# A change to a kernel

A Trainium2 kernel in raw Bass. Each change is traced through the code before it is run; then its result is given, and at the end why.

## The inputs

From the reference program:

~~~python
D_MODEL = 1024
BATCH = 1
SEQ = 512
DEPTH = 2
DEC_BATCH = 1
DEC_SEQ = 32
PAST_LEN = 256
CHUNK = 64
NORM_EPS = 1e-6
A_HEADS = 4
A_DK = 128
A_DV = 128
A_W = A_HEADS * A_DV
A_COLS = 4 * A_W + 2 * A_HEADS
FORGET_BIAS_LO = 3.0
FORGET_BIAS_HI = 6.0
B_HEADS = 8
B_KV = 2
B_GROUP = B_HEADS // B_KV
B_HD = 64
B_W = B_HEADS * B_HD
B_COLS = B_W + 2 * B_KV * B_HD
WINDOW = 128
WIN_CHUNKS = WINDOW // CHUNK
NUM_BUCKETS = 32
REL_MAX_DIST = 256
C_HEADS = 8
C_HD = 64
C_W = C_HEADS * C_HD
C_DECAY_LORA = 64
C_AAA_LORA = 64
C_GATE_LORA = 128
C_COLS = 3 * C_W + C_DECAY_LORA + C_AAA_LORA + C_GATE_LORA
GN_EPS = 64e-5
N_BRANCH = 3
IN_COLS = A_COLS + B_COLS + C_COLS + N_BRANCH * D_MODEL
D_FF = -(-8 * D_MODEL // (3 * 256)) * 256
kernel_name = 'hybrid_streaming_encoder_step'
~~~

The reference program's inputs, by name, type and shape:

~~~text
x_prompt: float32 [1, 512, 1024]
x_sample: float32 [1, 32, 1024]
cache_swa_k: float32 [2, 1, 128, 2, 64]
cache_swa_v: float32 [2, 1, 128, 2, 64]
state_mlstm_c: float32 [2, 1, 4, 128, 128]
state_mlstm_n: float32 [2, 1, 4, 128]
state_mlstm_m: float32 [2, 1, 4]
state_rwkv_s: float32 [2, 1, 8, 64, 64]
state_rwkv_shift: float32 [2, 1, 1, 1792]
w_in: float32 [2, 1024, 7688]
norm_mix_pre: float32 [2, 1024]
norm_mix_post: float32 [2, 1024]
norm_ffn_pre: float32 [2, 1024]
norm_ffn_post: float32 [2, 1024]
a_gate_bias: float32 [2, 8]
a_norm: float32 [2, 512]
rel_bias: float32 [32, 8]
b_sinks: float32 [2, 8]
c_mu: float32 [2, 1792]
c_w0: float32 [2, 512]
c_w_w2: float32 [2, 64, 512]
c_a0: float32 [2, 512]
c_w_a2: float32 [2, 64, 512]
c_w_g2: float32 [2, 128, 512]
c_k_k: float32 [2, 512]
c_k_a: float32 [2, 512]
c_r_k: float32 [2, 512]
c_gn_g: float32 [2, 512]
c_gn_b: float32 [2, 512]
w_branch_a: float32 [2, 512, 1024]
w_branch_b: float32 [2, 512, 1024]
w_branch_c: float32 [2, 512, 1024]
w_out: float32 [2, 1024, 1024]
w_ffn_in: float32 [2, 1024, 5632]
w_ffn_out: float32 [2, 2816, 1024]
~~~

## The kernel

This version passes the check below. Parts that the changes do not touch are left out, as marked.

~~~python
import math
from contextlib import ExitStack
import numpy as np
import concourse.bass as bass
from concourse import mybir
P = 128
D = 1024
TP, TS = 512, 32
T = TP + TS
DEPTH = 2
KD = D // P
A_H, A_W = 4, 512
A_COLS = 4 * A_W + 2 * A_H
B_W, B_HD = 512, 64
B_COLS = 768
C_W, C_H = 512, 8
C_COLS = 1792
CT = C_COLS // P
OFF_B = A_COLS
OFF_C = A_COLS + B_COLS
OFF_G = OFF_C + C_COLS
D_FF = 2816
KF = D_FF // P
WINDOW = 128
CHUNK = 64
NORM_EPS, GN_EPS = 1e-6, 64e-5
HALF = T // 2
SPLIT_C = 256
CW = TP + 1 + TS
# ... lines 30 to 36 stand in the diff
PARAM_ROWS = [("norm_mix_pre", KD), ("norm_mix_post", KD), ("norm_ffn_pre", KD), ("norm_ffn_post", KD),
              ("c_mu", CT), ("state_rwkv_shift", CT), ("a_norm", 4), ("c_w0", 4), ("c_a0", 4), ("c_k_k", 4),
              ("c_k_a", 4), ("c_r_k", 4), ("c_gn_g", 4), ("c_gn_b", 4)]
PARAM_AT, _n = {}, 0
for _name, _rows in PARAM_ROWS:
    PARAM_AT[_name] = _n
    _n += _rows
NPARAM = _n
def group(g):
    return (P, P * g) if g < 4 else (TS, TP)
def shape_constants():
    c = {}
    v = np.zeros((P, 8))
    v[:, 0] = NORM_EPS
    v[:, 1] = GN_EPS
    v[:, 2] = 10 * math.log(2)
    v[:, 3] = 1.0
    c["scalars"] = v
    c["ident"] = np.eye(P)
    c["ones"] = np.ones((P, P))
    c["headones"] = np.kron(np.eye(2), np.ones((64, 64)))
# ... lines 58 to 74 left out
    at, cols, parts = {}, 0, []
    for k, x in c.items():
        at[k] = (cols, x.shape[1])
        cols += x.shape[1]
# ... lines 79 to 90 left out
class Count:
    def __init__(self, sem):
        self.sem, self.value, self.seen = sem, 0, {}
    def inc(self, ins, n=1):
        ins.then_inc(self.sem, n)
        self.value += n
    def wait_next(self, eng, who, n=1):
        self.seen[who] = self.seen.get(who, 0) + n
        eng.wait_ge(self.sem, self.seen[who])
class Lane:
    def __init__(self, eng, chain):
        self.eng, self.chain = eng, chain
    def __call__(self, ins, count=None):
        c = count or self.chain
        c.inc(ins)
        self.eng.wait_ge(c.sem, c.value)
class Bank:
# ... lines 108 to 119 left out
    def filled(self, ins, reader, mark=None):
        self.full[reader].inc(ins)
# ... lines 122 to 130 left out
def weave(items, fillers):
    total = sum(WEIGHT.get(i[0], 1.0) for i in items)
    out, used, at = [], 0, 0.0
    for item in items:
        out.append(item)
        at += WEIGHT.get(item[0], 1.0)
        upto = min(len(fillers), int(at * len(fillers) / total + 1e-6))
        out += fillers[used:upto]
        used = upto
# ... lines 140 to 143 left out
def make_plan():
    plan = [("load_x",)]
    for l in range(DEPTH):
        plan += [("norm_pre", l, 0)]
        plan += [("cols_a", l, 0), ("cols_a", l, 1), ("norm_late", l, 0, 3), ("cols_a", l, 2), ("norm_late", l, 3, 6)]
        plan += [("cols_a", l, 16), ("norm_late", l, 6, 8), ("cols_a", l, 3), ("cols_a", l, 4)]
        plan += [("load_late",)] if l == 0 else []
        plan += [("a_rows", l), ("cols_a", l, 5), ("cols_a", l, 6), ("a_rows_exp", l), ("cols_a", l, 7), ("a_rows_put", l)]
        plan += [("cols_a", l, 8), ("a_rows_get", l), ("bias_put", l), ("cols_a", l, 9), ("a_tokens", l), ("cols_a", l, 10)]
        plan += [("cols_a", l, 11), ("bias_get", l), ("cols_a", l, 12), ("a_log", l, 0), ("cols_a", l, 13)]
        more = [("cols_a", l, j) for j in (14, 15)] + [("cols_b", l, j) for j in range(6)]
# ... lines 155 to 180 left out
        products = []
        for b, m in GATES[:2 * KD]:
            products += [("gate", l, b, m), ("branch", l, b, m)]
        products = products[1:]
        plan += weave(c, products)
# ... lines 186 to 199 left out
GEMMS = {"cols_c": "act", "cols_a": "act", "cols_b": "act", "gate": "act", "branch": "dve", "mix": "act",
# ... lines 201 to 204 left out
def early(s):
    return s[0] == "cols_a" and s[2] in EARLY
def third(s):
    return s[0] == "cols_a" and s[2] == 2 or s[0] == "ffn_gate" and s[2] == 1
# ... lines 209 to 212 left out
def build(nc, a, o):
# ... lines 214 to 222 left out
    rows_dram = nc.dram_tensor("a_rows_kept", (2, A_H, T), F32, kind="Internal").ap()
# ... lines 224 to 226 left out
    def region(nbytes):
        at = base[0]
        base[0] += (nbytes + 63) // 64 * 64
        assert base[0] <= limit, (base[0], limit)
        return at
    def place(name, shape, at, dt=F32):
        n = 4 * int(np.prod(shape[1:]))
        assert at + n <= limit, (name, at + n, limit)
        return nc.alloc_sbuf_tensor_at(name, shape, dt, offset=at)
    def fixed(name, shape, dt=F32):
        return place(name, shape, region(4 * int(np.prod(shape[1:]))), dt)
    cst = fixed("consts", [P, NCONST])
    prm = fixed("params", [P, DEPTH, NPARAM])
    half_w0a0 = fixed("half_w0a0", [P, DEPTH, 8])
    bias_p = fixed("bias_prompt", [P, 4, KEYS])
    bias_s = fixed("bias_sample", [P, 2, KEYS_S])
    lora_at = region(4 * 1024)
    lora = place("lora", [P, 1024], lora_at)
    rstd_c = place("rstd_cols", [P, T], lora_at)
    ffn_t0 = place("ffn_tanh_even", [P, T], lora_at)
    sinks = fixed("sinks", [P, 8])
    gate_bias = fixed("gate_bias", [P, 1])
    m_init = fixed("m_init", [P, 1])
    shift_out = fixed("shift_out", [P, 2 * CT])
    stats = fixed("stats", [P, 64])
    shift_rows = fixed("shift_rows", [2 * CT, P])
    half_an = fixed("half_a_norm", [P, DEPTH, 4])
    mixers_at = region(4 * (2 * P + 2 * 4 * 64))
    kcache = place("b_k_cache", [P, P], mixers_at)
    vcache = place("b_v_cache", [P, P], mixers_at + 4 * P)
    s_nat = place("c_state_natural", [P, 4, 64], mixers_at + 4 * 2 * P)
    s_out = place("c_state_out", [P, 4, 64], mixers_at + 4 * (2 * P + 4 * 64))
    rstd_f = place("rstd_ffn", [P, T], mixers_at)
    x_at = region(4 * KD * T)
    x = place("x", [P, KD, T], x_at)
# ... lines 262 to 270 stand in the diff
    a_work = (craw_at + 4 * 2 * (CW + 1) + 63) // 64 * 64
    acols_at = (limit - 4 * 16 * T) // 64 * 64
    cc = place("c_cols", [P, CT, CW], cc_at)
    c_low = place("c_out_low", [P, 4, CW], cc_at, F32R)
    c_high = place("c_out_high", [P, 4, T], (cc_at + 4 * 4 * CW + 31) // 32 * 32, F32R)
    craw = place("c_raw", [P, 2, CW + 1], craw_at)
    acols = place("a_cols", [P, 16, T], acols_at)
    AK, AV, AO, AQ = 0, 4, 8, 12
    def worker(start):
        at = [start]
        def w(name, shape, dt=F32):
            t = place(name, shape, at[0], dt)
            at[0] += (4 * int(np.prod(shape[1:])) + 31) // 32 * 32
            return t
        w.end = lambda: at[0]
        return w
    w = worker(x_at)
    bq = w("b_queries", [P, 4 * T])
    bkv = w("b_keys_values", [P, 2, T])
    sc_even = w("b_scores_even", [P, 4, KEYS])
    kout = w("b_k_out", [P, 2, P])
    assert w.end() <= x_at + 4 * KD * T
    merged = place("merged", [P, KD, T], x_at)
# ... lines 294 to 322 left out
    gate_c = place("gate_tanh_c", [P, KD, T], a_rb_at)
# ... lines 324 to 332 left out
    sc_odd = place("b_scores_odd", [P, 4, KEYS], g_all_at)
    pt0 = place("b_probsT_first", [P, 512], a_work)
    pt1 = place("b_probsT_second", [P, 512], a_work + 4 * 4 * T)
    n_out = place("a_n_out", [8, P], a_work + 4 * 5 * T)
# ... lines 337 to 352 left out
    squares = place("squares", [P, KD, T], acols_at)
    mixed = place("mixed", [P, KD, T], acols_at + 4 * KD * T)
    rstd = place("rstd", [P, T], a_work)
# ... lines 356 to 360 left out
    ffn_y = place("ffn_y", [P, KD, T], xnh_at)
    sq2 = place("squares_ffn", [P, KD, T], xnh_at + 4 * KD * T)
# ... lines 363 to 372 left out
    y_tok = place("y_tokens", [P, 5, D], arena)
    a_low = place("a_out_low", [P, 4, T], acols_at + 4 * AQ * T, F32R)
    a_high_at = ((a_rb_at + 4 * (2 * 1024 + 2 * 512) + 31) // 32 * 32, (rest + 4 * 4 * T + 31) // 32 * 32)
    assert a_high_at[0] + 4 * 2 * T <= bh_at and a_high_at[1] + 4 * 2 * T <= acols_at + 4 * AQ * T
    a_high_two = [place(f"a_out_high{i}", [P, 2, T], at_, F32R) for i, at_ in enumerate(a_high_at)]
# ... lines 378 to 382 left out
    with ctx:
# ... lines 384 to 395 left out
        landed = [count(f"weights_landed{i}") for i in range(NRAW)]
        high_ready, low_ready = count("w_high_ready"), count("w_low_ready")
        vec_ready = count("w_split_by_dve")
        products = count("products_done")
        emptied = {r: count(f"products_emptied_by_{r}") for r in ("act", "dve")}
        xn_part, xh_ready, xl_ready = count("xn_ready"), count("xn_high_ready"), count("xn_low_ready")
        sq_ready = count("squares_ready")
        chains = {e: count(f"{e}_steps") for e in ("act", "dve", "pe", "pool")}
        ld_const, ld_sample, ld_prm, ld_layer = (count(n) for n in ("consts_in", "x_sample_in", "params_in", "layer_in"))
        ld_prm0 = count("first_params_in")
        ld_first = count("first_consts_in")
        ld_tile = [count(f"x_tile_in{t}") for t in range(4)]
        bias_out, bias_in = count("bias_written"), count("bias_read")
        stored = count("outputs_stored")
        flows = {}
        def flow(name):
            if name not in flows:
                flows[name] = count(name)
            return flows[name]
        units = [s for s in plan if s[0] in GEMMS]
# ... lines 416 to 426 stand in the diff
                if plan[i - 1][0] == "norm_pre":
                    at_ = plan[i - 1]
                ahead[at_] = list(range(made, max(made, upto)))
                made = max(made, upto)
        by_vec = [n for i, s in enumerate(plan) if s[0] == "norm_post" for n in ahead[s]]
        low_no, vec_no = {}, {n: i + 1 for i, n in enumerate(by_vec)}
        for n in range(len(split_units)):
            if n not in vec_no:
                low_no[n] = len(low_no) + 1
        def wait_low(eng, n, half=1):
            if n in vec_no:
                eng.wait_ge(vec_ready.sem, vec_no[n])
            else:
                eng.wait_ge(low_ready.sem, 2 * low_no[n] - 1 + half)
        def half_blocks(s):
            nk = nk_of(s)
            return [slice(0, nk // 2), slice(nk // 2, nk)]
        tiles, reads, held, turn_of = {}, {"act": 0, "dve": 0}, {}, 0
        for s in units:
            key = s[:3] if s[0] == "ffn_out" else s
            if key not in tiles:
                r = reader_of(s)
                reads[r] += 1
                pair = 2 if third(s) else turn_of % 2
                tiles[key] = (pair, r, reads[r], held.get(pair) if pair < 2 else None)
                held[pair] = (r, reads[r])
                turn_of += pair < 2
        def unit_parts(s):
            kind, l = s[0], s[1]
            def cols(src, c0, n=P, m0=0, rows=None):
                v = src[l] if rows is None else src[l, rows[0]:rows[1]]
                nk = v.shape[0] // P
                return ((slice(0, P), slice(0, nk), slice(m0, m0 + n)),
                        v[:, c0:c0 + n].rearrange("(k p) m -> p k m", p=P))
            if kind == "cols_c":
                return [cols(a["w_in"], OFF_C + s[2] * P)]
            if kind == "cols_a":
                if s[2] < 16:
                    return [cols(a["w_in"], s[2] * P)]
                return [cols(a["w_in"], 4 * A_W, A_H, 0), cols(a["w_in"], 4 * A_W + A_H, A_H, 32)]
            if kind == "cols_b":
                if s[2] < 4:
                    return [cols(a["w_in"], OFF_B + s[2] * 64, 64, 0), cols(a["w_in"], OFF_B + 256 + s[2] * 64, 64, 64)]
                return [cols(a["w_in"], OFF_B + s[2] * P)]
            if kind == "gate":
                return [cols(a["w_in"], OFF_G + s[2] * D + s[3] * P)]
            if kind == "branch":
                c0 = s[3] * P
                if s[2] == 1:
                    v = a["w_branch_b"][l].rearrange("(v m d) n -> v d m n", v=2, d=64)
                    return [((slice(64 * i, 64 * i + 64), slice(0, 4), slice(0, P)), v[i, :, :, c0:c0 + P])
                            for i in range(2)]
                return [cols(a["w_branch_a" if s[2] == 0 else "w_branch_c"], c0)]
            if kind == "mix":
                return [cols(a["w_out"], s[2] * P)]
            if kind == "ffn_gate":
                return [cols(a["w_ffn_in"], s[2] * P)]
            if kind == "ffn_up":
                return [cols(a["w_ffn_in"], D_FF + s[2] * P)]
            k0 = 8 * s[3]
            return [cols(a["w_ffn_out"], s[2] * P, rows=(k0 * P, min(k0 + 8, KF) * P))]
        landed_at = {}
        tot = [0] * NRAW
        for i, s in enumerate(units):
            tot[i % NRAW] += 16 * len(unit_parts(s))
            landed_at[s] = (i % NRAW, tot[i % NRAW])
        def nk_of(s):
            return 4 if s[0] == "branch" else (min(8, KF - 8 * s[3]) if s[0] == "ffn_out" else 8)
# ... lines 495 to 498 left out
        def norm_base(l, w_):
            return KD * (4 * l + w_)
# ... lines 501 to 514 left out
        def _(pe):
            def mm(out, lhsT, rhs, start=True, stop=True):
                return pe.matmul(out, lhsT, rhs, start=start, stop=stop, skip_group_check=True)
            def order_after(ins):
                chains["pe"].inc(ins)
                pe.wait_ge(chains["pe"].sem, chains["pe"].value)
            done_k = {}
            def gemm(s, rh=None, rl=None, rhs=None, first=True, last=True, cut=HALF, wait_k=False, k0=0, nk=8, steps=8):
                ks = range(done_k.get(s, 0), min(nk, done_k.get(s, 0) + steps))
# ... lines 524 to 527 left out
                pair, reader, turn, earlier = tiles[key]
                if s in split_no:
                    slot = split_no[s] % NSPLIT
                    if ks[0] == 0:
                        wait_low(pe, split_no[s], 0)
                else:
                    at, value = landed_at[s]
                    slot = unit_no[s] % NRAW
                    if ks[0] == 0:
                        pe.wait_ge(landed[at].sem, value)
                if first and ks[0] == 0:
                    if earlier:
                        pe.wait_ge(emptied[earlier[0]].sem, earlier[1])
                    if pair == 2:
                        for b in (2, 3):
                            bank[b].claim(pe)
                            bank[b].also = (emptied[reader].sem, turn)
                for k in ks:
                    if s in split_no and k == nk // 2:
                        wait_low(pe, split_no[s])
                    if wait_k:
# ... lines 549 to 555 stand in the diff
                        pieces = [(0, 0, 0, cut), (1, 0, cut, T - cut)]
                        for b, to, at, n in pieces:
                            last_mm = mm(gp[:, 2 * pair + b, to:to + n], wt, act_[:, at:at + n],
                                         start=first and k == 0 and i == 0 and to == 0,
                                         stop=last and k == nk - 1 and i == len(passes) - 1)
                if ks[-1] == nk - 1:
                    products.inc(last_mm)
            unit_at = [0]
            def product(s, steps=8):
                kind = s[0]
                if kind == "branch":
                    l, b, m = s[1:]
                    if b == 0:
                        gemm(s, rh=a_high, rl=a_low, nk=4, steps=steps)
                    elif b == 1:
                        gemm(s, rhs=[bh[:, k, :] for k in range(4)], nk=4, steps=steps)
                    else:
                        gemm(s, rh=c_high, rl=c_low, nk=4, steps=steps)
                else:
                    hi, lo = (uh, ul) if early(s) else (xh, xl)
                    gemm(s, rh=hi, rl=lo, cut=SPLIT_C if kind == "cols_c" or (kind == "cols_b" and s[2] < 4) else HALF,
                         wait_k=s in steps_of, steps=steps)
            def fillable(s):
                return (s[0] in ("cols_b", "cols_c", "gate") or (s[0] == "cols_a" and 12 <= s[2] < 16)
                        or (s[0] == "branch" and s[2] < 2 and s[3] > 0))
            def fill(steps, on=True):
                u = unit_at[0]
                while steps > 0 and u < len(units) and u < unit_at[0] + 1 + on and fillable(units[u]):
                    s = units[u]
# ... lines 585 to 589 left out
            def norm_pre(l, w_):
                pair = units[unit_at[0]:unit_at[0] + 2]
# ... lines 592 to 594 left out
                for k in range(KD):
                    for s in pair:
                        product(s, 1)
                    pe.wait_ge(sq_ready.sem, norm_base(l, w_) + k + 1)
# ... lines 599 to 603 left out
                if w_ == 0:
                    steps_of.add(("cols_a", l, 5))
            def post_sums(l, w_):
                src = squares if w_ == 1 else sq2
# ... lines 608 to 612 left out
            def norm_post(l, w_):
                src = squares if w_ == 1 else sq2
                pe.wait_ge(sq_ready.sem, norm_base(l, w_) + KD)
# ... lines 616 to 820 left out
            def a_chunk(l, g):
                n, at = group(g)
                if g == 0:
                    pe.wait_ge(emptied["act"].sem, tiles[("cols_a", l, 11)][2])
                    pe.wait_ge(emptied["dve"].sem, tiles[("cols_a", l, EARLY[-1])][2])
# ... lines 826 to 885 left out
            def b_shape(c):
                if c == 8:
                    return TS, 2, TP, KEYS_S, P, TS
                nk = CHUNK * min(3, c + 1)
                return CHUNK, 4, CHUNK * c, nk, min(nk, P), max(nk - P, 0)
            def b_scores(l, c):
                n, nt, at, nk, first_n, second_n = b_shape(c)
                keys = ks[:, :] if c == 8 else bkv[:, 0, at + CHUNK - nk:at + CHUNK]
# ... lines 894 to 898 left out
                for i in range(per):
                    for v in range(2):
                        r = slice(64 * v, 64 * v + 64)
                        last = mm(mp[v][:, i * nk:(i + 1) * nk], bq[r, 4 * at + i * P:4 * at + (i + 1) * P], keys[r, :])
                        if i == per - 1:
                            bank[v].filled(last, "dve")
            def b_out(l, c):
                n, nt, at, nk, first_n, second_n = b_shape(c)
# ... lines 907 to 922 left out
                for part in range(2 if second_n else 1):
                    for v in range(2):
                        r = slice(64 * v, 64 * v + 64)
                        w_ = per * P
                        start = at + CHUNK - nk
# ... lines 928 to 932 left out
                        probs = (pt0[0:first_n, v * w_:(v + 1) * w_], pt1[0:second_n, v * w_:(v + 1) * w_])[part]
                        last = mm(mp[2][r, 0:w_], vals, probs, start=part == 0, stop=part == 1 or not second_n)
# ... lines 935 to 948 left out
            for s in plan:
# ... lines 950 to 960 left out
                elif kind in ("cols_c", "cols_a", "cols_b", "gate", "ffn_gate", "ffn_up", "branch"):
# ... lines 962 to 971 left out
                elif kind == "mix":
                    if s[2] == KD - 1:
                        gemm(s, rh=xh, rl=xl, steps=6)
                        post_sums(s[1], 1)
                    gemm(s, rh=xh, rl=xl, wait_k=s[2] == 0)
                elif kind == "ffn_out":
                    l, m, q = s[1:]
                    if m == 0:
                        flow("hidden").wait_next(pe, "pe", nk_of(s))
                    if m == KD - 1 and q == 2:
                        gemm(s, rh=hid_h, rl=hid_l, k0=8 * q, nk=nk_of(s), first=False, steps=3)
                        post_sums(l, 3)
                    gemm(s, rh=hid_h, rl=hid_l, k0=8 * q, nk=nk_of(s), first=q == 0, last=q == 2)
# ... lines 985 to 1000 left out
        def _(act):
# ... lines 1002 to 1004 left out
            def split_high(n):
                s = split_units[n]
                if n >= NSPLIT:
                    act.wait_ge(products.sem, unit_no[split_units[n - NSPLIT]] + 1)
                at, value = landed_at[s]
                act.wait_ge(landed[at].sem, value)
                for ks_ in half_blocks(s):
                    high_ready.inc(fn(wh[:, n % NSPLIT, ks_], wraw[:, unit_no[s] % NRAW, ks_], ACT.Copy))
            def product_done(s):
                act.wait_ge(products.sem, unit_no[s] + 1)
                return tiles[s[:3] if s[0] == "ffn_out" else s][0]
            def load_x():
                for name, rows in PARAM_ROWS:
                    ld_prm0.inc(act.dma_start(prm_rows[PARAM_AT[name]:PARAM_AT[name] + rows, 0, :], param_source(0, name)), 16)
                for t in range(4):
                    bank[3].read(act, "act")
                    step(fn(x[:, 4:8, t * P:(t + 1) * P], mp[3][:].rearrange("p (k n) -> p k n", n=P), ACT.Copy),
                         bank[3].empty["act"])
                bank[1].read(act, "act")
                step(fn(prm[:, 0, :], mp[1][:, 0:NPARAM], ACT.Copy), bank[1].empty["act"])
                flow("x_even").wait_next(act, "act")
            def load_late():
                bank[2].read(act, "act")
                step(fn(prm[:, 1, :], mp[2][:, 0:NPARAM], ACT.Copy), bank[2].empty["act"])
            def log_table():
                step(fn(stats[0:1, 56:57], C("scalars", 3, 1)[0:1], ACT.Ln))
            def factor(dst):
                for b in range(2):
                    bank[b].read(act, "act")
                    step(fn(dst[:, b * HALF:(b + 1) * HALF], mp[b][:, 0:HALF], ACT.Ln, scale=1.0 / D,
                            bias=C("scalars", 0, 1)), bank[b].empty["act"])
                step(fn(dst[:], dst[:], ACT.Exp, scale=-0.5), flow("rstd"))
            def norm_pre(l, w_):
                g0 = PARAM_AT["norm_mix_pre" if w_ == 0 else "norm_ffn_pre"]
                hi = uh if w_ == 0 else xh
                for k in range(KD):
                    if l or w_:
# ... lines 1042 to 1048 stand in the diff
                if w_ == 2:
                    act.wait_ge(flow("c_state_stored").sem, 32 * (l + 1))
                factor(rstd_c if w_ == 0 else rstd_f)
            def norm_late(l, k0, k1):
                for k in range(k0, k1):
                    xn_part.wait_next(act, "act")
                    xh_ready.inc(fn(xh[:, k, :], squares[:, k, :], ACT.Copy))
            def cols_c(s):
                l, j = s[1:]
                i = l * CT + j
                pair = product_done(s)
                if i >= 2:
                    act.wait_ge(flow("c_col").sem, i - 1)
                step(fn(craw[:, j % 2, 1:1 + TP].rearrange("p (b n) -> p b n", b=2),
                        gp[:, 2 * pair:2 * pair + 2, 0:SPLIT_C], ACT.Copy))
                step(fn(craw[:, j % 2, TP + 2:TP + 2 + TS], gp[:, 2 * pair + 1, SPLIT_C:SPLIT_C + TS], ACT.Copy),
                     emptied["act"])
                at = PARAM_AT["state_rwkv_shift"] + j
                step(fn(craw[:, j % 2, TP + 1:TP + 2], prm[:, l, at:at + 1], ACT.Copy), flow("c_raw"))
            def c_shift_out(l):
                bank[0].read(act, "act")
# ... lines 1070 to 1150 left out
            def cols_a(s):
# ... lines 1152 to 1216 left out
            def b_exps(l, c):
                nt = 2 if c == 8 else 4
                nk = KEYS_S if c == 8 else CHUNK * min(3, c + 1)
                sc, s0 = scores[c % 2], 24 * (c % 2)
                flow("b_max").wait_next(act, "act")
                for t in range(nt):
                    step(fn(sc[:, t, 0:nk], sc[:, t, 0:nk], ACT.Exp, bias=stats[:, s0 + 4 + t:s0 + 5 + t],
                            accum_out=stats[:, s0 + 12 + t:s0 + 13 + t]))
                step(fn(stats[:, s0 + 8:s0 + 8 + nt], stats[:, s0 + 8:s0 + 8 + nt], ACT.Exp), flow("b_exp"))
            def b_out(l, c):
                n, nt, at = (TS, 2, TP) if c == 8 else (CHUNK, 4, CHUNK * c)
                nk = KEYS_S if c == 8 else CHUNK * min(3, c + 1)
                bank[2].read(act, "act")
                step(fn(pt0[0:min(nk, P), 0:nt * P], mp[2][0:min(nk, P), 0:nt * P], ACT.Copy), bank[2].empty["act"])
# ... lines 1231 to 1245 left out
            def merge_high(k):
                flow("merged").wait_next(act, "act")
                xh_ready.inc(fn(xh[:, k, :], merged[:, k, :], ACT.Copy, scale=0.5))
            def merge_split(l):
                merge_high(KD - 1)
            for s in plan:
# ... lines 1252 to 1264 left out
                elif kind == "cols_a":
                    if not early(s):
                        cols_a(s)
# ... lines 1268 to 1271 left out
                elif kind == "mix":
                    pair = product_done(s)
                    sq_ready.inc(fn(halves(squares[:, s[2], :]), pair_view(pair), ACT.Square))
# ... lines 1275 to 1284 left out
                elif kind == "ffn_out":
                    if s[3] == 2:
                        pair = product_done(s)
                        sq_ready.inc(fn(halves(sq2[:, s[2], :]), pair_view(pair), ACT.Square))
# ... lines 1289 to 1320 left out
                for n in ahead.get(s, ()) if kind != "norm_post" else ():
                    split_high(n)
        @block.vector
        def _(dve):
            step = Lane(dve, chains["dve"])
            tt, stt, ts = dve.tensor_tensor, dve.scalar_tensor_tensor, dve.tensor_scalar
            MUL, ADD, SUB, MAX, MIN = ALU.mult, ALU.add, ALU.subtract, ALU.max, ALU.min
            def product_done(s):
                dve.wait_ge(products.sem, unit_no[s] + 1)
# ... lines 1330 to 1349 left out
            def step_low(l, w_, k):
                g0 = PARAM_AT["norm_mix_pre" if w_ == 0 else "norm_ffn_pre"]
                hi, lo = (uh, ul) if w_ == 0 else (xh, xl)
                dve.wait_ge(xh_ready.sem, split_base(l, 0 if w_ == 0 else 3) + k + 1)
                step(stt(out=lo[:, k, :], in0=x[:, k, :], scalar=prm[:, l, g0 + k:g0 + k + 1], in1=hi[:, k, :].bitcast(F32),
                         op0=MUL, op1=SUB), xl_ready)
            def norm_pre(l, w_):
                if l == 0 and w_ == 0:
                    for k in range(KD):
                        step_low(l, w_, k)
                else:
                    step_low(l, w_, KD - 1)
            def norm_late(l, k0, k1):
                g0 = PARAM_AT["norm_mix_pre"]
                def low(k):
                    dve.wait_ge(xh_ready.sem, split_base(l, 1) + k + 1)
                    step(tt(xl[:, k, :], squares[:, k, :], xh[:, k, :].bitcast(F32), SUB), xl_ready)
                for k in range(k0, k1):
                    step(stt(out=squares[:, k, :], in0=x[:, k, :], scalar=prm[:, l, g0 + k:g0 + k + 1], in1=rstd_c[:],
                             op0=MUL, op1=MUL), xn_part)
                    if k > k0:
                        low(k - 1)
                low(k1 - 1)
            def split_both(n):
                s = split_units[n]
# ... lines 1375 to 1384 stand in the diff
                after = (l, 2) if w_ == 1 else (l + 1, 0)
                for n in ahead[("norm_post", l, w_)]:
                    split_both(n)
                flow("rstd").wait_next(dve, "dve")
                if w_ == 1:
                    dve.wait_ge(flow("x_back").sem, 16 * (l + 1))
                def scaled(k):
                    step(stt(out=tmp[:, k, :], in0=src[:, k, :], scalar=prm[:, l, g0 + k:g0 + k + 1], in1=rstd[:],
                             op0=MUL, op1=MUL))
                scaled(0)
                for k in range(KD):
                    step(tt(x[:, k, :], x[:, k, :], tmp[:, k, :], ADD), flow("x_new"))
                    if k + 1 < KD:
                        scaled(k + 1)
                        if after[0] < DEPTH:
                            step_low(*after, k)
            def cols_a(s):
                l, j = s[1:]
                if j == EARLY[0]:
                    flow("rstd").wait_next(dve, "dve")
                pair = product_done(s)
# ... lines 1406 to 1413 left out
            def cols_c(s):
# ... lines 1415 to 1418 left out
                raw, d = craw[:, j % 2, :], cc[:, j, :]
                step(dve.tensor_copy(view(shift_out[:], [[CT, 2]], j), view(raw, [[TS + 1, 2]], TP)),
                     flow("shift_cols") if j == CT - 1 else None)
                step(tt(d, raw[:, 0:CW], raw[:, 1:CW + 1], SUB))
                mu = PARAM_AT["c_mu"] + j
                step(stt(out=cc[:, j, :], in0=d, scalar=prm[:, l, mu:mu + 1], in1=raw[:, 1:CW + 1], op0=MUL, op1=ADD),
                     flow("c_col"))
            C1 = -0.5 * math.exp(-0.5)
            def c_prep(l, g):
# ... lines 1428 to 1446 left out
                step(tt(f4(decay_log), f4(cum), f4(decay_log), SUB), flow("c_cum"))
# ... lines 1448 to 1480 left out
            def c_gram(l, g):
# ... lines 1482 to 1491 left out
                for r in rows:
# ... lines 1493 to 1495 left out
                    step(tt(it_, eye, it_, SUB))
# ... lines 1497 to 1506 left out
            def c_level(l, g, k):
# ... lines 1508 to 1514 left out
                for b, dst in ((3, inv), (2, invT)):
# ... lines 1516 to 1518 left out
                    for r in rows:
                        d = dst[r, 0:ni, 0:L]
                        step(tt(d, d, by_head(b, r), SUB), bank[b].empty["dve"] if r is rows[-1] else None)
# ... lines 1522 to 1554 left out
            def c_out_low(f):
                flow("c_out_high").wait_next(dve, "dve")
                step(tt(c_low[:, f, 0:T], cc[:, f, 0:T], c_high[:, f, 0:T].bitcast(F32), SUB), flow("c_h") if f == 3 else None)
# ... lines 1558 to 1575 left out
            def a_rows(l):
# ... lines 1577 to 1581 left out
                step(tt(r_lf[q, :], r_in[q, :], r_wk[q, :], SUB))
# ... lines 1583 to 1587 left out
                step(tt(r_g[q, :], r_f[q, :], r_m[q, :], SUB))
                step(dve.memset(rows3[0:68, :], 0.0))
                step(tt(rows3[q, :], r_li[q, :], r_f[q, :], SUB))
# ... lines 1591 to 1600 left out
            def a_tokens(l):
                dve.wait_ge(products.sem, unit_no[("cols_a", l, EARLY[-1])] + 1)
# ... lines 1603 to 1608 left out
            def a_log(l, g):
                n, at = group(g)
                if g == 0:
                    dve.wait_ge(flow("a_spread").sem, 32 * (l + 1))
                    flow("a_cols_t").wait_next(dve, "dve")
                    dve.wait_ge(emptied["act"].sem, tiles[("cols_a", l, 11)][2])
# ... lines 1615 to 1650 left out
            def a_scale(l):
# ... lines 1652 to 1655 left out
                dve.wait_ge(emptied["act"].sem, tiles[("cols_a", l, 15)][2])
# ... lines 1657 to 1666 left out
            def a_out_low(l):
                for h in range(4):
                    flow("a_out_high").wait_next(dve, "dve")
                    step(tt(a_low[:, h, :], acols[:, AQ + h, :], a_high[:, h].bitcast(F32), SUB), flow("a_h") if h == 3 else None)
# ... lines 1671 to 1679 left out
            def b_scores(l, c):
                nt, nk = b_shape(c)
# ... lines 1682 to 1688 left out
                for v in range(2):
                    bank[v].read(dve, "dve")
                    bias = bias_s[:, v:v + 1, :] if c == 8 else bias_p[:, 2 * v:2 * v + 2, KEYS - nk:KEYS]
                    step(stt(out=sc[:, per * v:per * v + per, 0:nk], in0=mp[v][:, 0:per * nk].rearrange("p (i k) -> p i k", k=nk),
                             scalar=B_HD ** -0.5, in1=bias, op0=MUL, op1=ADD), bank[v].empty["dve"])
                sink = sinks[:, 4:4 + nt] if c == 8 else sinks[:, 0:nt]
                step(dve.tensor_reduce(col(0), sc[:, 0:nt, 0:nk], AX.X, MAX))
                step(tt(col(0), col(0), sink, MAX))
                step(tt(col(2), sink, col(0), SUB))
                step(ts(col(1), col(0), -1.0, None, MUL), flow("b_max"))
            def b_normalise(c):
                nt, nk = b_shape(c)
# ... lines 1701 to 1705 left out
                step(tt(sc[:, 0:nt, 0:nk], sc[:, 0:nt, 0:nk], view(stats[:], [[1, nt], [0, nk]], s0 + 20), MUL),
                     flow("b_probs"))
            def b_out(l, c):
                nt, nk = b_shape(c)
                if nk > P:
                    bank[3].read(dve, "dve")
                    step(dve.tensor_copy(pt1[0:nk - P, 0:nt * P], mp[3][0:nk - P, 0:nt * P]), bank[3].empty["dve"])
# ... lines 1713 to 1728 left out
            def merge_low(l, k):
                dve.wait_ge(xh_ready.sem, split_base(l, 2) + k + 1)
                step(stt(out=xl[:, k, :], in0=merged[:, k, :], scalar=0.5, in1=xh[:, k, :].bitcast(F32),
                         op0=MUL, op1=SUB), xl_ready)
            def hidden_low(j):
                flow("hidden_high").wait_next(dve, "dve")
                step(tt(hid_l[:, j, :], ffn_p[:, j % 2, :], hid_h[:, j, :].bitcast(F32), SUB), flow("hidden"))
            for s in plan:
# ... lines 1737 to 1747 left out
                elif early(s):
                    cols_a(s)
# ... lines 1750 to 1777 left out
                elif kind == "mix" or (kind == "ffn_out" and s[3] == 2):
                    sq, m, w_ = (squares, s[2], 1) if kind == "mix" else (sq2, s[2], 3)
                    if 0 < m < KD - 1:
                        dve.wait_ge(sq_ready.sem, norm_base(l, w_) + m + 1)
                        step(tt(sq[:, 0, :], sq[:, 0, :], sq[:, m, :], ADD), flow("squares_added") if m == KD - 2 else None)
                elif kind in ("cols_a", "cols_b", "gate", "ffn_out", "store_y", "a_rows_exp", "c_state_out",
                              "c_rsqrt", "a_rows_put", "a_rows_get", "bias_put", "bias_get",
                              "a_state_out", "a_state_put", "b_put", "c_shift_put", "c_state_put"):
                    pass
                else:
                    {"c_prep": c_prep, "c_gram": c_gram, "c_level": c_level, "c_chain": c_chain, "c_finish": c_finish,
                     "c_scale": c_scale, "c_keys": c_keys, "c_scaled": c_scaled, "a_norm": a_norm,
                     "c_gate_in": c_gate_in, "c_variance": c_variance,
                     "a_chunk_out": a_chunk_out, "a_out": a_out, "a_scale": a_scale,
                     "a_rows": a_rows, "a_chunk": a_chunk, "a_tokens": a_tokens, "a_out_split": a_out_low, "a_log": a_log, "b_values": b_values, "b_scores": b_scores,
                     "b_out": b_out}[kind](*s[1:])
        @block.sync
        def _(sp):
            with nc.allow_non_contiguous_dma(reason="small vectors"):
                def put(c, dst, src):
                    c.inc(sp.dma_start(dst, src), 16)
                put(ld_first, cst[:, 0:FIRST], consts_dram[:, 0:FIRST])
                for t in range(4):
# ... lines 1801 to 1811 stand in the diff
                        free_raw(u - NRAW)
# ... lines 1813 to 1818 stand in the diff
                for name, rows in PARAM_ROWS:
                    put(ld_prm, prm_rows[PARAM_AT[name]:PARAM_AT[name] + rows, 1, :], param_source(1, name))
                put(ld_const, cst[:, FIRST:], consts_dram[:, FIRST:])
                def bias_put():
                    flow("bias_line").wait_next(sp, "sp")
                    put(bias_out, bias_dram.rearrange("h (q n) -> h q n", n=256), view(bias_line[:], [[0, 64], [1, 256]]))
                def bias_get():
                    bias_out.wait_next(sp, "sp", 16)
                    h0 = bias_dram
                    for hh in range(2):
                        for t in range(4):
                            head = 4 * (t // 2) + 2 * (t % 2) + hh
                            src = bass.AP(tensor=h0.tensor, offset=h0.offset + head * 64 * 256 + 63,
                                          ap=[[255, 64], [1, KEYS]])
                            put(bias_in, bias_p[64 * hh:64 * hh + 64, t, :], src)
                    for kv in range(2):
                        for m in range(4):
                            src = bass.AP(tensor=h0.tensor, offset=h0.offset + (4 * kv + m) * 64 * 256 + 63,
                                          ap=[[255, TS], [1, KEYS_S]])
                            put(bias_in, bias_s[TS * m:TS * m + TS, kv, :], src)
                def vec(ap):
                    return ap.rearrange("(n u) -> n u", u=1)
                for s in plan:
                    kind, l = s[0], s[1] if len(s) > 1 else 0
                    if kind in GEMMS and unit_no[s] + NRAW < len(units):
                        load_unit(units[unit_no[s] + NRAW])
                    if kind == "norm_late" and s[2] == 0:
                        sp.wait_ge(sq_ready.sem, KD * (4 * l + 1))
                        put(flow("x_kept"), x_dram, x[:].rearrange("p k t -> p (k t)"))
                        if l > 0:
                            sp.wait_ge(products.sem, unit_no[("mix", l - 1, 0)] + 1)
                            sp.wait_ge(flow("b_stored").sem, 96 * l)
# ... lines 1851 to 1868 left out
                    if kind == "c_shift_put":
                        flow("shift_rows").wait_next(sp, "sp")
# ... lines 1871 to 1873 left out
                    if kind == "c_state_put":
                        bank[3].wait_emptied(sp, ("c_state", l, s[2]))
                        put(flow("c_state_stored"),
                            o["p_rwkv_s" if s[2] == 3 else "s_rwkv_s"][l, 0].rearrange("(p q) i j -> (q i) p j", q=2), s_out[:])
                    if kind == "mix" and s[2] == 2:
                        sp.wait_ge(products.sem, unit_no[("mix", l, 0)] + 1)
                        sp.wait_ge(flow("x_kept").sem, 16 * (l + 1))
                        put(flow("x_back"), x[:].rearrange("p k t -> p (k t)"), x_dram)
                    if kind == "a_rows_put":
                        if l > 0:
                            sp.wait_ge(flow("a_spread").sem, 32 * l)
                        sp.wait_ge(products.sem, unit_no[("cols_a", l, EARLY[-1])] + 1)
                        sp.wait_ge(emptied["dve"].sem, tiles[("cols_a", l, EARLY[-1])][2])
# ... lines 1887 to 1891 left out
                        flow("a_inter").wait_next(sp, "sp")
                        put(flow("a_rows_out"), rows_dram[0], r_g[0:4, :])
                        put(flow("a_rows_out"), rows_dram[1], r_in[0:4, :])
                    if kind == "a_rows_get":
                        flow("a_rows_out").wait_next(sp, "sp", 32)
                        for i, dst in enumerate((g_all, in_all)):
                            put(flow("a_spread"), dst[:], bass.AP(tensor=rows_dram.tensor, offset=rows_dram.offset + i * A_H * T,
                                                                  ap=[[0, P], [T, A_H], [1, T]]))
                    if kind == "a_state_put":
                        bank[3].wait_emptied(sp, ("a_n", l))
# ... lines 1902 to 1907 left out
                    if kind == "b_put":
                        bank[2].wait_emptied(sp, ("b_values", l))
# ... lines 1910 to 1912 left out
                        put(done, pk, kout[:, 0, :])
                        put(done, pv, va[:, 3, :])
                        sp.wait_ge(flow("b_cache_in").sem, 32 * (l + 1))
                        put(done, sk_[0:WINDOW - TS], kcache[TS:P, :])
                        put(done, sv[0:WINDOW - TS], vcache[TS:P, :])
                        put(done, sk_[WINDOW - TS:], kout[0:TS, 1, :])
                        put(done, sv[WINDOW - TS:], va[0:TS, 4, :])
                for half in range(2):
                    c0 = slice(512 * half, 512 * half + 512)
                    bank[half].wait_emptied(sp, ("y", half))
                    for t in range(4):
                        put(stored, o["y_prompt"][0, t * P:(t + 1) * P, c0], y_tok[:, t, c0])
                    put(stored, o["y_sample"][0][:, c0], y_tok[0:TS, 4, c0])
                for c in (stored, flow("shift_stored"), flow("c_state_stored"), flow("a_state_stored"), flow("b_stored")):
                    sp.wait_ge(c.sem, c.value)
        @block.gpsimd
        def _(pool):
            step = Lane(pool, chains["pool"])
            def low_part(s):
                n = split_no[s]
# ... lines 1933 to 1939 stand in the diff
                flow("c_ss").wait_next(pool, "pool")
                step(pool.tensor_tensor(gv(scratch, n), cc[:, 0:4, at:at + n],
# ... lines 1942 to 1948 stand in the diff
                    c_keys(*s[1:])
                for n in ahead.get(s, ()) if s[0] != "norm_post" else ():
                    low_part(split_units[n])
_INS = ['x_prompt', 'x_sample', 'cache_swa_k', 'cache_swa_v', 'state_mlstm_c', 'state_mlstm_n', 'state_mlstm_m',
        'state_rwkv_s', 'state_rwkv_shift', 'w_in', 'norm_mix_pre', 'norm_mix_post', 'norm_ffn_pre', 'norm_ffn_post',
        'a_gate_bias', 'a_norm', 'rel_bias', 'b_sinks', 'c_mu', 'c_w0', 'c_w_w2', 'c_a0', 'c_w_a2', 'c_w_g2', 'c_k_k',
        'c_k_a', 'c_r_k', 'c_gn_g', 'c_gn_b', 'w_branch_a', 'w_branch_b', 'w_branch_c', 'w_out', 'w_ffn_in', 'w_ffn_out']
_STATES = [("swa_k", (DEPTH, 1, WINDOW, 2, 64)), ("swa_v", (DEPTH, 1, WINDOW, 2, 64)), ("mlstm_c", (DEPTH, 1, 4, P, P)),
           ("mlstm_n", (DEPTH, 1, 4, P)), ("mlstm_m", (DEPTH, 1, 4)), ("rwkv_s", (DEPTH, 1, 8, 64, 64)),
           ("rwkv_shift", (DEPTH, 1, 1, C_COLS))]
_OUTS = ([("y_prompt", (1, TP, D)), ("y_sample", (1, TS, D))] + [("p_" + n, s) for n, s in _STATES]
         + [("s_" + n, s) for n, s in _STATES])
def kernel(**inputs):
    import concourse.bacc as _bacc
    from concourse.bass_utils import run_bass_kernel_spmd as _run
    nc = _bacc.Bacc("TRN2", target_bir_lowering=False, num_devices=1)
    arrays, a, o = {}, {}, {}
    for name in _INS:
        v = np.ascontiguousarray(inputs[name])
        arrays[f"in_{name}"] = v
# ... lines 1969 to 1974 left out
~~~

## The check

Each version is built for the chip and then run in the instruction-level simulator with its race detector on. The run must end, and the outputs must be finite and agree with the reference within bounds. A version can fail by a data race, a semaphore race, a deadlock, NaN or inf, wrong values, a read of memory that it has not written, or a refusal by the build. The simulator fills memory that was never written with NaN and refuses most reads of bytes that still belong to an earlier tile.

## Change 1, to the kernel above

~~~diff
--- before.py
+++ after.py
@@ -30,7 +30,7 @@
 Y_CUT = 273
 KEYS = WINDOW + CHUNK
 KEYS_S = WINDOW + TS
-NRAW, NSPLIT = 3, 3
+NRAW, NSPLIT = 5, 4
 GROUPS = 5
 C_KEPT = 6
 VW = 130
@@ -262,9 +262,10 @@
     xnh_at = region(2 * 4 * KD * T)
     xh = place("xn_high", [P, KD, T], xnh_at, F32R)
     xl = place("xn_low", [P, KD, T], xnh_at + 4 * KD * T, F32R)
-    wraw = fixed("w_raw", [P, NRAW, 8, P])
+    wraw_at = region(4 * NRAW * 8 * P)
+    wraw = place("w_raw", [P, NRAW, 8, P], wraw_at)
     wh = fixed("w_high", [P, NSPLIT, 8, P], F32R)
-    wl = fixed("w_low", [P, NSPLIT, 8, P], F32R)
+    wl = place("w_low", [P, NRAW, 8, P], wraw_at, F32R)
     arena = base[0]
     cc_at = arena
     craw_at = (cc_at + 4 * CT * CW + 63) // 64 * 64
@@ -416,11 +417,11 @@
         unit_no = {s: i for i, s in enumerate(units)}
         split_units = [s for s in units if not unsplit(s)]
         split_no = {s: i for i, s in enumerate(split_units)}
-        ahead, made = {}, 3
+        ahead, made = {}, 4
         for i, s in enumerate(plan):
             if s[0] in GEMMS:
                 u = unit_no[s]
-                upto = sum(unit_no[t] <= u + (3 if s in split_no else 2) for t in split_units)
+                upto = sum(unit_no[t] <= u + 4 for t in split_units)
                 at_ = s
                 if plan[i + 1][0] == "norm_post":
                     at_ = plan[i + 1]
@@ -549,7 +550,7 @@
                         xl_ready.wait_next(pe, "pe")
                     if rhs is None:
                         passes = [(wh[:, slot, k], rh[:, k0 + k]), (wh[:, slot, k], rl[:, k0 + k]),
-                                  (wl[:, slot, k], rh[:, k0 + k])]
+                                  (wl[:, unit_no[s] % NRAW, k], rh[:, k0 + k])]
                     else:
                         passes = [(wraw[:, slot, k], rhs[k])]
                     for i, (wt, act_) in enumerate(passes):
@@ -1042,7 +1043,7 @@
                         flow("x_new").wait_next(act, "act")
                     xh_ready.inc(fn(hi[:, k, :], x[:, k, :], ACT.Copy, scale=prm[:, l, g0 + k:g0 + k + 1]))
                     sq_ready.inc(fn(squares[:, k, :], x[:, k, :], ACT.Square))
-                    if l == 0 and w_ == 0 and k < 3:
+                    if l == 0 and w_ == 0 and k < 4:
                         split_high(k)
                     if k == KD - 2:
                         log_table()
@@ -1375,10 +1376,10 @@
                 dve.wait_ge(products.sem, unit_no[split_units[n - NSPLIT]] + 1)
                 at, value = landed_at[s]
                 dve.wait_ge(landed[at].sem, value)
-                nk, slot = nk_of(s), n % NSPLIT
-                raw = wraw[:, unit_no[s] % NRAW, 0:nk]
-                step(dve.tensor_copy(wh[:, slot, 0:nk], raw))
-                step(tt(wl[:, slot, 0:nk], raw, wh[:, slot, 0:nk].bitcast(F32), SUB), vec_ready)
+                nk, slot, high = nk_of(s), unit_no[s] % NRAW, n % NSPLIT
+                raw = wraw[:, slot, 0:nk]
+                step(dve.tensor_copy(wh[:, high, 0:nk], raw))
+                step(tt(wl[:, slot, 0:nk], raw, wh[:, high, 0:nk].bitcast(F32), SUB), vec_ready)
             def norm_post(l, w_):
                 g0 = PARAM_AT["norm_mix_post" if w_ == 1 else "norm_ffn_post"]
                 src, tmp = (mixed, squares) if w_ == 1 else (ffn_y, sq2)
@@ -1801,11 +1802,7 @@
                     put(ld_tile[t], x_tok[:, t, :], a["x_prompt"][0, t * P:(t + 1) * P, :])
                 put(ld_sample, x_tok[0:TS, 4, :], a["x_sample"][0])
                 def free_raw(u):
-                    s = units[u]
-                    if s in split_no:
-                        wait_low(sp, split_no[s])
-                    else:
-                        sp.wait_ge(products.sem, unit_no[s] + 1)
+                    sp.wait_ge(products.sem, u + 1)
                 def load_unit(s):
                     u = unit_no[s]
                     if u >= NRAW:
@@ -1813,6 +1810,8 @@
                     for (ps, ks_, ms), src in unit_parts(s):
                         put(landed[u % NRAW], wraw[ps, u % NRAW, ks_, ms], src)
                 for s in units[0:NRAW]:
+                    if s[0] == "cols_a" and s[2] == 16:
+                        flow("slot_cleared").wait_next(sp, "sp")
                     load_unit(s)
                 put(ld_prm, table[:], a["rel_bias"])
                 put(ld_prm, bucket[:], bucket_dram)
@@ -1933,7 +1932,7 @@
                 slot = unit_no[s] % NRAW
                 for half, ks_ in enumerate(half_blocks(s)):
                     pool.wait_ge(high_ready.sem, 2 * low_no[n] - 1 + half)
-                    low_ready.inc(pool.tensor_tensor(wl[:, n % NSPLIT, ks_], wraw[:, slot, ks_],
+                    low_ready.inc(pool.tensor_tensor(wl[:, slot, ks_], wraw[:, slot, ks_],
                                                      wh[:, n % NSPLIT, ks_].bitcast(F32), ALU.subtract))
             def c_keys(l, g):
                 n, at, nch, L = c_group(g)
@@ -1942,7 +1941,8 @@
                                         view(prm[:, l, PARAM_AT["c_r_k"]:], [[1, 4], [0, n]]), ALU.mult))
                 flow("c_kprime").wait_next(pool, "pool")
                 step(pool.tensor_tensor(scratch[:, 0:4 * n], scratch[:, 0:4 * n], kprime[:, 0:4 * n], ALU.mult), flow("c_rk"))
-            for n in range(3):
+            step(pool.memset(wraw[:, 3], 0.0), flow("slot_cleared"))
+            for n in range(4):
                 low_part(split_units[n])
             for s in plan:
                 if s[0] == "c_keys":
~~~

### Trace

1. The diff, hunk by hunk.
- `NRAW, NSPLIT` go from 3, 3 to 5, 4: slot counts of `wraw` and `wh`, and the number of `landed` semaphores.
- `wl` loses its own region and is placed at `wraw_at` with `NRAW` slots, as F32R over the F32 `wraw`.
- `made` starts at 4; `upto` looks ahead `u + 4`.
- PE's third pass reads `wl[:, unit_no[s] % NRAW, k]`.
- ACT runs `split_high(k)` for k < 4 in the first `norm_pre`.
- DVE `split_both` writes the low part into the raw slot.
- `free_raw(u)` always waits `products >= u + 1`.
- SP waits on `slot_cleared` before loading `("cols_a", 0, 16)`.
- Pool `low_part` writes `wl[:, slot]` over `wraw[:, slot]`.
- Pool zeroes `wraw[:, 3]`, increments `slot_cleared`, then runs four `low_part`.

2. Space. One slot is 8 × 128 × 4 = 4096 bytes per partition. Before: 3 + 3 + 3 slots = 36864 bytes. After: 5 + 4 slots = 36864 bytes. `arena` does not move. Three semaphores are added; the `count` definition is left out.

3. Units in plan order: u0 = cols_a 0, u1 = cols_a 1, u2 = cols_a 2, u3 = cols_a 16, u4 = cols_a 3, u5 = cols_a 4, u6 = cols_a 5. `unsplit` is left out; `product` passes `rhs` only for branch b == 1, so split number n equals u through the early plan. Raw slots: u0..u4 take 0..4, u5 takes 0. `wh` slots: n0..n3 take 0..3, n4 takes 0.

4. Unit u3. `unit_parts` gives two parts, columns 0:4 and 32:36 of each k block. The remaining columns of slot 3 are never loaded, yet `split_high` reads `wraw[:, 3, ks_]` whole. Is that a read of unwritten bytes? `pool.memset(wraw[:, 3], 0.0)` writes the slot and increments `slot_cleared`; SP waits for 1; the two DMAs raise `landed[3]` to 32; ACT waits `landed[3] >= 32`. The chain memset, DMA, ACT read, Pool read is ordered by semaphores throughout. GpSimd memset on SBUF is legal. Slot 4 is fully loaded by u4. In layer 1 the same unit finds an earlier unit's finite low parts in the other columns.

5. In-place low part. `low_part` waits `high_ready >= 2*low_no - 1 + half`, which ACT's Copy of that same half increments on completion. For n = 0: half 0 (k 0:4) waits 1, half 1 (k 4:8) waits 2. Pool overwrites a half only after ACT has finished reading it, and the halves are disjoint bytes. The output coincides exactly with the first input, element for element. In `split_both`, `step` on the copy waits for its completion before the subtraction overwrites `raw`. Closed.

6. PE reads. `wait_low(pe, n, 0)` at k = 0 and `wait_low(pe, n)` at k = nk // 2 are unchanged. Writer and reader both index `wl` by `unit_no % NRAW`: n = 5 uses raw slot 0 and `wh` slot 1 on both sides. The writer names the bytes `wl` as F32R and the matmul reads them under that name.

7. Slot reuse. The load of u + 5 overwrites slot u % 5 after `products >= u + 1`. `products.inc(last_mm)` fires once per unit at k = nk − 1, and the Trainium skill, page "TensorE: Matmul & The Clock Gate", states that matmuls complete in program order. The product of u follows `low_ready`, which follows `high_ready`, or `vec_ready` for a unit that DVE splits, so all ACT, Pool, DVE and PE accesses of the slot precede the DMA. For `ffn_out`, `if ks[-1] == nk - 1` does not depend on `last`, so each of the q units counts. The `wh` slot is reused after `products >= unit_no[split_units[n - 4]] + 1`; Pool's read of that `wh` slot precedes the product.

8. Deadlock on ACT's look-ahead. At plan step u, ACT runs the handler and then `split_high` for units up to u + 4. For u = 0: `upto` = 5, `ahead` = [4], attached to `norm_pre` because the previous plan item is `norm_pre`. `split_high(4)` waits `products >= 1` and `landed[4]`, preloaded. PE's `norm_pre` interleaves u0 and u1 over k and needs `xh_ready`, `xl_ready` and splits 0, 1, all issued inside ACT's and DVE's `norm_pre`. For u = 1: n = 5 waits `products >= 2` and a load needing `products >= 1`. In general n = u + 4 waits for product u and a load needing product u − 1. The old code with a split s waited n = u + 3 on product u: the depth is the same.

9. The unsplit case. At an unsplit unit u the look-ahead was u + 2, because a load of u + 3 needed product u. Now the load of u + 4 needs product u − 1 only. The `wh` wait goes back four split units from u + 4; with an unsplit unit inside the window that is u − 1 or earlier. No wait reaches a product later than the current step.

10. Deadlock on SP. The load of u + 5 is issued at plan step u and now blocks SP until product u. Previously, at a split unit u, SP blocked until unit u was split, which is earlier. SP items later in the plan (`x_kept`, `a_rows_put`, `x_back`) now follow product u. Does product u need such an item? All engines walk the same plan order and product u sits at the same position as SP's wait. `x_back` already waits on product `("mix", l, 0)` and is consumed in `norm_post`. `fill` runs PE ahead by at most unit_at + 1; its weights were loaded five steps earlier and split four steps earlier. Lines 155–180 and 186–199 of the plan are left out.

11. The `norm_post` case. For s the last `mix`, `ahead` moves to `norm_post`, where DVE's `split_both(n)` handles n = u + 4. It waits on product u and on a load SP issued at step u − 1. The next unit follows `norm_pre`, whose `ahead` entry is the u + 5 unit, handled by ACT after its `norm_pre`: it waits for product u + 1, which PE forms inside `norm_pre`, as in step 8. The earliest four splits stay outside `vec_no`, so `low_no` is 1..4 and ACT and Pool count alike.

12. Start-up. SP's wait on `slot_cleared` needs only Pool's first instruction. `split_high(3)` at k = 3 waits on `landed[3]`, which SP issues before the parameter loads. `wait_next` is used once, by one waiter, against one increment. `landed_at` totals are rebuilt from `NRAW`; each slot has one unit in flight, since the next load waits for the product. In the last steps `upto` saturates at `len(split_units)` and `unit_no[s] + NRAW < len(units)` stops the loads.

13. Unsplit units. Branch b == 1 reads `wraw[:, slot, k]` after `landed`, with `slot = unit_no % NRAW`; its two DMAs cover all 128 partitions, k 0:4. The earlier `wl` writes in that slot precede the DMA through `free_raw`.

14. Weighing. No fault follows from the printed lines. The riskiest new access is the DMA into a slot that PE reads as `wl`, closed by `sp.wait_ge(products.sem, u + 1)`; next is the partly loaded slot 3, closed by the memset and `slot_cleared`. Residual risks are a cycle through the left-out plan lines with the later SP wait, and the treatment of two names on the same bytes. The forecast is that the version passes.

Verdict before the run: it passes the check (chance of passing: 70 in 100).

### Result

The version read memory that it had not written, or went out of bounds.

~~~text
RuntimeError: Attempt to read data for sbuf tensor w_raw_72 (id: 29) accessed memory that's potentially conflicting with
  - w_low_74 (line 235, 
~~~

## Trying a fix

The message, cut after "(line 235, ", refuses a read of `w_raw_72` (id 29) on bytes last written as `w_low_74`. The change's `wl = place("w_low", ..., wraw_at, F32R)` gives both names one slot. Full loads hand a slot back to `w_raw`, but `("cols_a", l, 16)` loads only columns 0:4 and 32:36. Its memset covers only slot 3 in layer 0. A layer has 161 units, so in layer 1 the unit is number 164, slot 4; unit 159, an `ffn_out` with eight k blocks, likely left low parts there. The splitter then reads `wraw` whole. A repair can rewrite every column as `w_raw` before that read. Loading full width does so in either layer under the existing `landed` count; a second memset would need a new handshake. The other printed units load all they read.

~~~diff
--- before.py
+++ after.py
@@ -465,5 +465,5 @@
                 if s[2] < 16:
                     return [cols(a["w_in"], s[2] * P)]
-                return [cols(a["w_in"], 4 * A_W, A_H, 0), cols(a["w_in"], 4 * A_W + A_H, A_H, 32)]
+                return [cols(a["w_in"], 4 * A_W, 32, 0), cols(a["w_in"], 4 * A_W + A_H, P - 32, 32)]
             if kind == "cols_b":
                 if s[2] < 4:
~~~

The two DMAs now write 32 + 96 = 128 columns in all eight k blocks, so no `w_low` byte survives to the read. Rows 0:4 and 32:36 keep their weights, and there are still two parts, hence 32 counts. The other rows now carry neighbouring finite weights, where the passing kernel carried leftovers. Remaining risks are a left-out line sensitive to those rows, a hidden second conflict between the two names, and a deadlock in left-out plan lines. Chance of passing: 77 in 100.

The patched version passed the check.

The pass confirms that loading every column removes the refused read; it does not identify the reader or slot, and the patched version was not run on a chip. The patch keeps the slots and the look-ahead of the change and adds only wider loads. It quiets the check rather than removing a fault that a chip would likely meet: the bytes that it rewrites feed only the output rows outside 0:4 and 32:36. That no result depends on those rows rests partly on left-out lines. "A layer has 161 units" and the slot 4 drawn from it rest partly on left-out plan lines. `pool.memset(wraw[:, 3], 0.0)` and the `slot_cleared` wait now look redundant and could go.

## Why change 1 failed

The rule comes from the check's description: most reads of bytes that still belong to an earlier tile are refused, this one among them, whatever their values. Before the change `wl` had its own region, so stale columns of a raw slot stayed `w_raw`.

Likely only the checker objects (not run on a chip): the stale values are finite, a weight column feeds only its own output partition, and the patched version puts unrelated `w_in` columns there.

The trace in hindsight. Step 4 reached the place and dismissed it: "In layer 1 the same unit finds an earlier unit's finite low parts in the other columns." It assumed that finite bytes may be read, without asking under which tensor they were last written. Steps 1, 5 and 6 state that the low part is written as `wl` over the raw slot, and the memset stands outside `for s in plan`, so it runs once. With the check's description, those facts give the failure.

Step 14 repeats the error: "the partly loaded slot 3, closed by the memset and `slot_cleared`" holds in layer 0 only. Step 4 also named only ACT's and Pool's reads, though step 11's n = u + 4 points to `split_both` in layer 1 as the likely reader. Step 8 says that all of splits 0 and 1 is issued inside ACT's and DVE's `norm_pre`; their low parts come from Pool's `low_part(split_units[n])` before its plan loop, which does not bear on this failure. The byte, slot and semaphore counts in steps 2, 3, 5 and 8 recount correctly.

To carry over. When a change places a second tensor on a ring buffer's bytes, check for every reuse of a slot, in every layer, that all bytes later read under the first name have been rewritten under that name, by the load or by another write. A clear issued once protects a partial load only until the second tensor is written on those bytes.
